# A change to a kernel

A Trainium2 kernel in Tile for eight cores. Each change is traced through the code before it is run; then its result is given, and at the end why.

## The inputs

From the reference program:

~~~python
D_MODEL = 1024
BATCH = 1
SEQ = 1024
DEPTH = 2
D_A = D_MODEL
CONV_W = 3
D_B = D_MODEL
DH_B = 128
G_B = D_B // DH_B
CHUNK = 128
D_C = D_MODEL
DH_C = 64
H_C = D_C // DH_C
QBLK = 128
IN_AB = 4 * D_A + 3 * D_B
IN_C = 4 * D_C
N_EVEN = (DEPTH + 1) // 2
N_ODD = DEPTH // 2
EPS = 1e-6
kernel_name = "hybrid_conv_sgmlp_stickbreak_adaln"
_drawn_inputs = setup_float32
def setup_float32(seed: int = 0) -> dict:
    key = jax.random.key(0)
    ks = jax.random.split(key, 16)
    def nrm(k, shape, scale):
        return jax.random.normal(k, shape, jnp.float32) * scale
    return {
        "x": nrm(ks[0], (BATCH, SEQ, D_MODEL), 1.0),
        "c": nrm(ks[1], (BATCH, D_MODEL), 1.0),
        "ln_g": 1.0 + nrm(ks[2], (DEPTH, D_MODEL), 0.1),
        "ada_w": nrm(ks[3], (DEPTH, D_MODEL, 3 * D_MODEL), D_MODEL ** -0.5),
        "ada_b": nrm(ks[4], (DEPTH, 3 * D_MODEL), 0.1),
        "w_in_ab": nrm(ks[5], (N_EVEN, D_MODEL, IN_AB), D_MODEL ** -0.5),
        "conv_w": nrm(ks[6], (N_EVEN, CONV_W, D_A), CONV_W ** -0.5),
        "sg_norm": 1.0 + nrm(ks[7], (N_EVEN, G_B, DH_B), 0.1),
        "sg_w": nrm(ks[8], (N_EVEN, G_B, CHUNK, CHUNK), CHUNK ** -0.5),
        "sg_b": 1.0 + nrm(ks[9], (N_EVEN, G_B, CHUNK), 0.1),
        "w_out_ab": nrm(ks[10], (N_EVEN, D_A + D_B, D_MODEL), (D_A + D_B) ** -0.5),
        "w_in_c": nrm(ks[11], (N_ODD, D_MODEL, IN_C), D_MODEL ** -0.5),
        "q_norm": 1.0 + nrm(ks[12], (N_ODD, DH_C), 0.1),
        "k_norm": 1.0 + nrm(ks[13], (N_ODD, DH_C), 0.1),
        "w_out_c": nrm(ks[14], (N_ODD, D_C, D_MODEL), D_C ** -0.5),
    }
def setup_float32(seed=0):
    import zlib
    import numpy as np
    out = dict(_drawn_inputs(seed))
    spreads = {}
    factors = {'q_norm': 5.259, 'k_norm': 4.702}
    for name, (base, spread) in spreads.items():
        noise = np.random.default_rng([zlib.crc32(name.encode()), seed]).standard_normal(out[name].shape)
        drawn = base * np.exp(spread * noise) if base else spread * noise
        out[name] = __import__('jax').numpy.asarray(drawn.astype(out[name].dtype))
    for name, factor in factors.items():
        out[name] = (out[name] * factor).astype(out[name].dtype)
    return out
def setup_inputs():
    return {k: jnp.asarray(v).astype(jnp.bfloat16) for k, v in setup_float32(0).items()}
~~~

## The kernel

This version passes the check below.

~~~python
from concourse import bass, mybir
dt = mybir.dt
AF = mybir.ActivationFunctionType
ALU = mybir.AluOpType
ET = mybir.EngineType
BF, FP = dt.bfloat16, dt.float32
S8 = ("core_a", "core_b", "hbm")
GROUPS = [list(range(8))]
EPS = 1e-6
NEG = -60000.0
D = 1024
HT = 512
OT = 64
LNEXP = "natural_log_exp_and_others"
def input_shard_spec():
    return {
        "ada_w": (None, None, S8),
        "ada_b": (None, S8),
        "conv_w": (None, None, S8),
        "sg_norm": (None, S8, None),
        "sg_w": (None, S8, None, None),
        "sg_b": (None, S8, None),
    }
def kernel(tc, ins, outs):
    nc = tc.nc
    out = outs[0]
    pe, act, dve, pool, sp = nc.tensor, nc.scalar, nc.vector, nc.gpsimd, nc.sync
    x = ins["x"][0]
    def after(i, j, sync=True):
        cls = mybir.DependencyClass.Sync if sync else mybir.DependencyClass.NoSync
        tc.add_manual_dep(i.ins, j.ins.name, mybir.DependencyInfo(cls, mybir.DependencyReason.DATA), reason="order")
    with tc.sbuf_pool(name="sb", bufs=1) as sb, tc.sbuf_pool(name="wk", bufs=3) as wk, tc.psum_pool(
        name="ps", bufs=1
    ) as ps, tc.manual_schedule(engines={ET.PE, ET.Activation, ET.DVE}):
        def pair(name, dtype=FP):
            return ps.tile([128, 2, HT], dtype, name=name, tag="pp", bufs=3)
        def obank(name, shape=(128, HT)):
            return ps.tile(list(shape), FP, name=name, tag="o", bufs=1)
        def misc(shape, dtype, name):
            return ps.tile(shape, dtype, name=name, tag="misc", bufs=1)
        def allgather(dst, src, pat, stream, kw="repeat"):
            with tc.collective(replica_groups=GROUPS, shared_outs=[dst], sems=1, stream=stream) as cc:
                (r,) = cc.sems
                inc = cc.remote_dma_broadcast_einops(dst, src, remote_sem=r, **{kw: pat})
                cc.wait_inc(r, inc, acquire=[dst])
        last = [None]
        def load(dst, src, gate=None):
            i = sp.dma_start(out=dst, in_=src)
            if last[0] is not None:
                after(i, last[0], sync=False)
            if gate is not None:
                after(i, gate)
            last[0] = i
            return i
        rows = sb.tile([30, 128], BF, name="rows")
        rows2 = sb.tile([5, 128], BF, name="rows2")
        act.dma_start(out=rows[0:8, :], in_=ins["c"][0].rearrange("(k p) -> k p", p=128))
        act.dma_start(out=rows[8:24, :], in_=ins["ln_g"].rearrange("l (k p) -> (l k) p", p=128))
        act.dma_start(out=rows[24:30, :], in_=ins["ada_b"].rearrange("l (k p) -> (l k) p", p=128))
        ada = [sb.tile([128, 8, 384], BF, name="ada0", tag="ada")]
        adav = ins["ada_w"].rearrange("l (k p) c -> l p k c", p=128)
        pid = sp.partition_id()
        xo = sb.tile([128, D], BF, name="xo")
        xov = x.rearrange("(c r i) d -> r c i d", c=4, r=8)[bass.ds(pid, 1)]
        for c in range(4):
            load(xo[32 * c : 32 * c + 32, :], xov[:, c, :, :].rearrange("o i d -> (o i) d"))
        load(ada[0][:], adav[0])
        w0 = [sb.tile([128, 8, 128], BF, name=f"w0_{j}", tag=f"w0_{j}") for j in range(7)]
        w0v = ins["w_in_ab"][0].rearrange("(k p) (j r c) -> j p k r c", p=128, j=7, r=8)
        w1 = [sb.tile([128, 8, 128], BF, name=f"w1_{j}") for j in range(4)]
        w1v = ins["w_in_c"][0].rearrange("(k p) (j r c) -> j p k r c", p=128, j=4, r=8)
        def load_slice(w, v, j, gate=None):
            return load(w[j][:], v[j][:, :, bass.ds(pid, 1), :].rearrange("p k o c -> p k (o c)"), gate)
        JB, JC, JX, JZ, JU, JV, JG = range(7)
        QJ, KJ, VJ, ZJ = range(4)
        load_slice(w0, w0v, JZ)
        load_slice(w0, w0v, JG)
        load(rows2[0:3, :], ins["conv_w"][0])
        for i, nm in ((3, "q_norm"), (4, "k_norm")):
            for h in range(2):
                load(rows2[i : i + 1, h * 64 : h * 64 + 64], ins[nm][:, :])
        sgw = sb.tile([128, 128], BF, name="sgw")
        load(sgw[:], ins["sg_w"][0, 0])
        sgn = sb.tile([128, 128], BF, name="sgn")
        pool.memset(sgn[:], 0.0)
        load(sgn[0:1, :], ins["sg_norm"][0])
        sgb = sb.tile([128, 128], BF, name="sgb")
        pool.memset(sgb[:], 0.0)
        load(sgb[0:1, :], ins["sg_b"][0])
        def const(name, v):
            t = sb.tile([128, 128], BF, name=name)
            pool.memset(t[:], v)
            return t
        ones = const("ones", 1.0)
        ident = sb.tile([128, 128], BF, name="ident")
        pool.affine_select(ident[:], ones[:], [[-1, 128]], ALU.is_equal, 0.0, base=0, channel_multiplier=1)
        mhalf = sb.tile([128, 4], FP, name="mhalf")
        pool.memset(mhalf[:], -0.5)
        epst = sb.tile([128, 1], FP, name="epst")
        pool.memset(epst[:], EPS)
        ssq = wk.tile([128, 1], FP, name="ssq")
        junk = wk.tile([128, D], BF, name="junk", tag="b1k", bufs=5)
        act.activation(junk[:], xo[:], AF.Square, accum_out=ssq[:])
        pt = misc([128, 30], BF, "pt")
        pe.transpose(pt[:], rows[:], ident[0:30, 0:30])
        wz = sb.tile([128, HT], BF, name="wz")
        dve.memset(wz[:], 0.0)
        warm = pair("warm")
        def warmup(n):
            for i in range(n):
                pe.matmul(warm[:, i % 2, :], ident[:], wz[:], start=True, stop=True)
        warmup(11)
        colv = sb.tile([128, 30], FP, name="colv")
        dve.tensor_copy(colv[:], pt[:])
        cact = sb.tile([128, 8], BF, name="cact")
        act.activation(cact[:], colv[:, 0:8], AF.Silu)
        ms = wk.tile([128, 1], FP, name="ms")
        dve.tensor_scalar(ms[:], ssq[:], 1.0 / D, EPS, ALU.mult, ALU.add)
        rs = wk.tile([128, 1], FP, name="rs")
        pool.tensor_tensor(rs[:], ms[:], mhalf[:, 0:1], ALU.pow)
        xhat = wk.tile([128, D], BF, name="xhat", tag="b1k", bufs=5)
        dve.tensor_scalar(xhat[:], xo[:], rs[:], None, ALU.mult)
        px = pair("px", BF)
        pxv = px[:].rearrange("p a b -> p (a b)").rearrange("p (k t) -> p k t", k=8)
        po = pair("po", BF)
        pov = po[:].rearrange("p a b -> p (a b)").rearrange("p (k t) -> p k t", k=8)
        xhT = [sb.tile([128, 8, n], BF, name=f"xhT{h}") for h, n in enumerate((32, 32, OT))]
        def mod_matvec(l):
            pm = misc([128, 3], FP, f"pm{l}")
            for b in range(3):
                for k in range(8):
                    pe.matmul(pm[:, b : b + 1], ada[l][:, k, b * 128 : b * 128 + 128], cact[:, k : k + 1], start=k == 0, stop=k == 7)
            mm = sb.tile([128, 3], FP, name=f"modm{l}")
            i = dve.tensor_tensor(mm[:], pm[:], colv[:, 24 + 3 * l : 27 + 3 * l], ALU.add)
            ma = sb.tile([128, 8, 3], FP, name=f"moda{l}")
            allgather(ma[:], mm[:], "R p f -> S p R f", f"mod{l}")
            return ma, i
        def mod_finish(l, ma):
            mv = sb.tile([128, 24], FP, name=f"modv{l}")
            i = dve.tensor_copy(mv[:], ma[:].rearrange("p r b -> p (r b)"))
            a = sb.tile([128, 8], FP, name=f"a{l}")
            dve.scalar_tensor_tensor(a[:], mv[:, 8:16], 1.0, colv[:, 8 + 8 * l : 16 + 8 * l], ALU.add, ALU.mult)
            return a, mv[:, 0:8], mv[:, 16:24], i
        ma0, mm0 = mod_matvec(0)
        for k in range(8):
            pe.transpose(pxv[:, k, :], xhat[:, k * 128 : k * 128 + 128], ident[:])
        xq = [sb.tile([128, 8, 8, 32], BF, name=f"xq{c}", tag=("xg0", "xq1")[c]) for c in range(2)]
        xg = {1: sb.tile([128, 8, 8, OT], BF, name="xg1", tag="xg1")}
        for c in range(2):
            dve.tensor_copy(xhT[c][:], pxv[:, :, 32 * c : 32 * c + 32])
            allgather(xq[c][:], xhT[c][:], "R p k f -> S p R k f", f"xa{c}")
        for k in range(8):
            pe.transpose(pov[:, k, :], xo[:, k * 128 : k * 128 + 128], ident[:])
        xoT = sb.tile([128, 8, 128], BF, name="xoT")
        act.copy(xoT[:], pov)
        a0, shift0, gate0, mv0 = mod_finish(0, ma0)
        pt2 = misc([128, 5], BF, "pt2")
        pe.transpose(pt2[:], rows2[:], ident[0:5, 0:5])
        colw = sb.tile([128, 5], FP, name="colw")
        dve.tensor_copy(colw[:], pt2[:])
        gq = sb.tile([128, 1], FP, name="gq")
        dve.tensor_scalar(gq[:], colw[:, 3:4], 0.125, None, ALU.mult)
        gk = colw[:, 4:5]
        warmup(3)
        pw = misc([128, 128], BF, "pw")
        pe.transpose(pw[:], sgw[:], ident[:])
        wT0 = sb.tile([128, 128], BF, name="wT0")
        dve.tensor_copy(wT0[:], pw[:])
        wT = sb.tile([128, 128], BF, name="wT")
        pool.affine_select(wT[:], wT0[:], [[1, 128]], ALU.is_ge, 0.0, base=0, channel_multiplier=-1)
        warmup(3)
        pn = misc([128, 128], FP, "pn")
        pe.matmul(pn[:], ones[:], sgn[:], start=True, stop=True)
        nbc = sb.tile([128, 128], FP, name="nbc")
        dve.tensor_copy(nbc[:], pn[:])
        warmup(4)
        for j in (JC, JX, JV, JB, JU):
            load_slice(w0, w0v, j, mv0)
        hist = [mv0, mv0]
        ada.append(sb.tile([128, 8, 384], BF, name="ada1", tag="ada"))
        def paced(dst, src):
            hist.append(load(dst, src, hist[-2]))
        wo = [sb.tile([128, 8, D], BF, name=f"wo{i}", tag=f"wo{i}") for i in range(2)]
        wov = ins["w_out_ab"][0].rearrange("(b k p) c -> b p k c", p=128, b=2)
        for c in range(2):
            cs = slice(c * HT, c * HT + HT)
            for b in range(2):
                for i in range(2):
                    paced(wo[b][:, 4 * i : 4 * i + 4, cs], wov[b][:, 4 * i : 4 * i + 4, cs])
            if c == 1:
                paced(ada[1][:], adav[1])
        for j in (QJ, KJ):
            hist.append(load_slice(w1, w1v, j, hist[-2]))
        negones = const("negones", -1.0)
        blk = const("blk", 0.0)
        zeros = const("zeros", 0.0)
        big = const("big", 1e38)
        amask = sb.tile([128, 128], BF, name="amask")
        lmask = sb.tile([128, 128], BF, name="lmask")
        negtri = sb.tile([128, 128], BF, name="negtri")
        pool.affine_select(negtri[:], negones[:], [[-1, 128]], ALU.is_ge, 0.0, base=0, channel_multiplier=1)
        pool.affine_select(amask[:], zeros[:], [[1, 128]], ALU.is_gt, NEG, base=0, channel_multiplier=-1)
        pool.affine_select(lmask[:], big[:], [[1, 128]], ALU.is_gt, 0.0, base=0, channel_multiplier=-1)
        pool.memset(blk[0:64, 0:64], 1.0)
        pool.memset(blk[64:128, 64:128], 1.0)
        pc = sb.tile([128, 2 + D], BF, name="pc")
        pool.memset(pc[:, 0:2], 0.0)
        kT = sb.tile([128, D], BF, name="kT")
        vn1 = sb.tile([128, 8, 128], BF, name="vn1")
        vT = sb.tile([128, 1 + D], BF, name="vT")
        pool.memset(vT[:, 0:1], 0.0)
        h0T = [sb.tile([128, 2, 2, HT], BF, name=f"h0T{k}", tag=f"h0T{k}") for k in range(4)]
        def nat(ap):
            return ap.rearrange("p r (c i) -> p c r i", c=2)
        def mod0(dst, src, k, on_act=False):
            if on_act:
                act.activation(dst, src, AF.Identity, bias=shift0[:, k : k + 1], scale=a0[:, k : k + 1])
                return
            dve.tensor_scalar(dst, src, a0[:, k : k + 1], shift0[:, k : k + 1], ALU.mult, ALU.add)
        def modulate_a(c):
            for k in range(8):
                dst = h0T[k // 2][:, k % 2, 0, 256 * c : 256 * c + 256].rearrange("p (r i) -> p r i", r=8)
                mod0(dst, xq[c][:, :, k, :], k, k % 3 == 2)
        def modulate_b():
            for k in range(8):
                dst = h0T[k // 2][:, k % 2, 1, :].rearrange("p (c r i) -> p c r i", c=2, r=8)
                mod0(dst, nat(xg[1][:, :, k, :]), k)
        def proj0(h, j, o):
            for k in range(8):
                pe.matmul(o, w0[j][:, k, :], h0T[k // 2][:, k % 2, h, :], start=k == 0, stop=k == 7)
        ym = [sb.tile([128, 8, 2, 2, 32], BF, name=f"ym{h}") for h in range(2)]
        ya = [sb.tile([128, 8, 2, OT], BF, name=f"ya{h}") for h in range(2)]
        def own(ap):
            return ap.rearrange("p (c r i) -> p c r i", c=2, r=8)
        def yview(h, b):
            return ym[h][:, :, b, :, :].rearrange("p r c i -> p c r i")
        def t512(name):
            return wk.tile([128, HT], BF, name=name, tag="t512", bufs=7)
        def gates(h):
            b = pair("zg")
            n = 2 if h == 0 else 1
            for c in range(n):
                t = slice(c * HT // n, (c + 1) * HT // n)
                for i, j in enumerate((JZ, JG)):
                    for k in range(8):
                        pe.matmul(b[:, i, t], w0[j][:, k, :], h0T[k // 2][:, k % 2, h, t], start=k == 0, stop=k == 7)
            s = wk.tile([128, 2, HT], BF, name="szg", tag="b1k", bufs=5)
            act.activation(s[:], b[:], AF.Silu)
            return s
        def conv(h, s):
            b = pair("cx")
            proj0(h, JC, b[:, 0, :])
            proj0(h, JX, b[:, 1, :])
            acs = t512("acs")
            act.copy(acs[:], b[:, 0, :])
            t0 = 2 + h * HT
            dve.tensor_tensor(pc[:, t0 : t0 + HT], b[:, 1, :], acs[:], ALU.mult)
            c0 = t512("c0")
            dve.tensor_scalar(c0[:], pc[:, t0 : t0 + HT], colw[:, 2:3], None, ALU.mult)
            c1 = t512("c1")
            dve.scalar_tensor_tensor(c1[:], pc[:, t0 - 1 : t0 - 1 + HT], colw[:, 1:2], c0[:], ALU.mult, ALU.add)
            c2 = t512("c2")
            dve.scalar_tensor_tensor(c2[:], pc[:, t0 - 2 : t0 - 2 + HT], colw[:, 0:1], c1[:], ALU.mult, ALU.add)
            c3 = t512("c3")
            dve.tensor_tensor(c3[:], c2[:], s[:, 0, :], ALU.mult)
            return c3
        def vproj(h):
            b = vmm(h)
            return vpost(b)
        def vmm(h, mid=None):
            b = pair("vs")
            for i in range(4):
                if i == 2 and mid:
                    mid()
                for k in range(8):
                    pe.matmul(
                        b[:, 0, i * 128 : i * 128 + 128], h0T[k // 2][:, k % 2, h, i * 128 : i * 128 + 128], w0[JV][:, k, :],
                        start=k == 0, stop=k == 7,
                    )
            return b
        pows = []
        def vpost(b, ln=False):
            vss = wk.tile([128, 4], FP, name="vss")
            for i in range(4):
                vj = wk.tile([128, 128], BF, name="vj")
                act.activation(vj[:], b[:, 0, i * 128 : i * 128 + 128], AF.Square, accum_out=vss[:, i : i + 1])
            if ln:
                vl = wk.tile([128, 4], FP, name="vl")
                act.activation(vl[:], vss[:], AF.Ln, bias=epst[:], scale=1.0 / 128)
                vrs = wk.tile([128, 4], FP, name="vrs")
                act.activation(vrs[:], vl[:], AF.Exp, scale=-0.5)
                return vscale(b, vrs)
            vms = wk.tile([128, 4], FP, name="vms")
            dve.tensor_scalar(vms[:], vss[:], 1.0 / 128, EPS, ALU.mult, ALU.add)
            vrs = wk.tile([128, 4], FP, name="vrs")
            pows.append(pool.tensor_tensor(vrs[:], vms[:], mhalf[:], ALU.pow))
            return vscale(b, vrs)
        def vscale(b, vrs):
            vn = wk.tile([128, HT], BF, name="vn", bufs=2)
            for i in range(4):
                dve.scalar_tensor_tensor(
                    vn[:, i * 128 : i * 128 + 128], b[:, 0, i * 128 : i * 128 + 128], vrs[:, i : i + 1], nbc[:], ALU.mult, ALU.mult
                )
            return b, vn
        def buproj_mm(h):
            b = pair("bu")
            proj0(h, JB, b[:, 0, :])
            proj0(h, JU, b[:, 1, :])
            return b
        def buproj(h, s, c3):
            return bupost(h, buproj_mm(h), s, c3)
        def bupost(h, b, s, c3):
            dve.tensor_tensor(yview(h, 0), own(b[:, 0, :]), own(c3[:]), ALU.mult)
            ub = t512("ub")
            dve.tensor_tensor(ub[:], b[:, 1, :], s[:, 1, :], ALU.mult)
            return ub
        def spatial(h, b, vn, ub):
            for i in range(4):
                o = b[:, 1, i * 128 : i * 128 + 128]
                pe.matmul(o, vn[:, i * 128 : i * 128 + 128], wT[:], start=True, stop=False)
                pe.matmul(o, ones[:], sgb[:], start=False, stop=True)
            dve.tensor_tensor(yview(h, 1), own(b[:, 1, :]), own(ub[:]), ALU.mult)
            allgather(
                ya[h][:].rearrange("p r b i -> p r (b i)"),
                ym[h][:].rearrange("p r b c i -> p r (b c i)"),
                "R p S f -> S p R f",
                f"y{h}",
                kw="rearrange",
            )
        modulate_a(0)
        modulate_a(1)
        sA = gates(0)
        act.copy(xhT[2][:], pxv[:, :, OT:128])
        allgather(xg[1][:], xhT[2][:], "R p k f -> S p R k f", "xa2")
        c3A = conv(0, sA)
        bA, vnA = vproj(0)
        modulate_b()
        ubA = buproj(0, sA, c3A)
        spatial(0, bA, vnA, ubA)
        sB = gates(1)
        c3B = conv(1, sB)
        x1T = [sb.tile([128, 8, OT], FP, name=f"x1T{h}") for h in range(2)]
        xg1 = [sb.tile([128, 8, 8, OT], BF, name=f"xh{h}", tag=f"xg{h}") for h in range(2)]
        def bc(v):
            return v.unsqueeze(2).broadcast_to([128, 8, OT])
        evac = {}
        def out0(h, between=None):
            sq = wk.tile([128, 8, OT], BF, name="sq", tag="o64", bufs=4)
            for half in range(2):
                if half == 1 and between:
                    between()
                b = obank("o0", (128, 4, OT)) if half == 0 else misc([128, 4, OT], FP, "o0b")
                for ct in range(4):
                    for k in range(16):
                        c = (4 * half + ct) * 128
                        pe.matmul(b[:, ct, :], wo[k // 8][:, k % 8, c : c + 128], ya[h][:, k % 8, k // 8, :], start=k == 0, stop=k == 15)
                hs = slice(4 * half, 4 * half + 4)
                for ct in range(4):
                    c = 4 * half + ct
                    evac[half] = dve.scalar_tensor_tensor(
                        x1T[h][:, c, :], b[:, ct, :], gate0[:, c : c + 1], xoT[:, c, h * OT : h * OT + OT], ALU.mult, ALU.add
                    )
                act.activation(sq[:, hs, :], x1T[h][:, hs, :], AF.Square)
            return sq
        def rstd1(sq):
            pss = misc([128, OT], FP, "pss")
            for ct in range(8):
                pe.matmul(pss[:], ones[:], sq[:, ct, :], start=ct == 0, stop=ct == 7)
            lnm = wk.tile([128, OT], FP, name="lnm", bufs=2)
            act.activation(lnm[:], pss[:], AF.Ln, bias=epst[:], scale=1.0 / D)
            rstd = wk.tile([128, OT], FP, name="rstd", bufs=2)
            act.activation(rstd[:], lnm[:], AF.Exp, scale=-0.5)
            return rstd[:].unsqueeze(1).broadcast_to([128, 8, OT])
        def f64(name):
            return wk.tile([128, 8, OT], FP, name=name, tag="f1k", bufs=4)
        def share1(h, h1):
            allgather(xg1[h][:], h1[:], "R p k f -> S p R k f", f"xb{h}")
        def split1(h, gate):
            hi = wk.tile([128, 8, OT], BF, name="hi", tag="o64", bufs=4)
            after(pool.tensor_copy(hi[:], x1T[h][:]), gate)
            lo = wk.tile([128, 8, OT], BF, name="lo", tag="o64", bufs=4)
            pool.tensor_tensor(lo[:], x1T[h][:], hi[:], ALU.subtract)
            return hi, lo
        def natural1(h, hl, b, eng):
            for cc in range(2):
                for s2 in range(2):
                    for n, v in enumerate(hl):
                        for q in range(4):
                            pe.matmul(
                                b[32 * q : 32 * q + 32, cc, s2 * 128 : s2 * 128 + 128], v[:, 2 * q + s2, 32 * cc : 32 * cc + 32], ident[:],
                                start=n == 0, stop=n == 1,
                            )
            eng(x1n[h][:], b)
        def gate_natural(gate):
            gd = wk.tile([128, 8, 128], BF, name="gd", tag="b1k", bufs=5)
            i = pool.tensor_tensor(
                gd[:], ident[:].unsqueeze(1).broadcast_to([128, 8, 128]), gate1.unsqueeze(2).broadcast_to([128, 8, 128]), ALU.mult
            )
            after(i, gate)
            return gd
        def gate_natural_mm(gd):
            b = misc([128, 256], FP, "gnp")
            for s2 in range(2):
                for q in range(4):
                    pe.matmul(
                        b[32 * q : 32 * q + 32, s2 * 128 : s2 * 128 + 128], ones[:, 0:32], gd[:, 2 * q + s2, :], start=True, stop=True
                    )
            act.copy(gnat[:], b[:])
        gnat = sb.tile([128, 256], FP, name="gnat")
        x1n = [sb.tile([128, 2, 256], FP, name=f"x1n{h}") for h in range(2)]
        qT = [sb.tile([128, HT], BF, name=f"qT{h}") for h in range(2)]
        zT = [None, None]
        zsp = [sb.tile([128, HT], FP, name=f"zsp{h}") for h in range(2)]
        def proj1(h, j, o, ks=range(8)):
            for k in ks:
                pe.matmul(own(o), w1[j][:, k, :], nat(xg1[h][:, :, k, :]), start=k == 0, stop=k == 7)
        def qksquare(b):
            s = wk.tile([128, 2, HT], BF, name="qsq", tag="b1k", bufs=5)
            act.activation(s[:], b[:], AF.Square)
            return s
        def qkstat1(s, r, t, m=None):
            m = misc([128, HT], FP, "qss1")[:] if m is None else m
            pe.matmul(m, blk[:], s[:, t, :], start=True, stop=True)
            act.activation(r[:, t, :], m, AF.Ln, bias=epst[:], scale=1.0 / 64)
            act.activation(r[:, t, :], r[:, t, :], AF.Exp, scale=-0.5)
        def qapply(h, b, r):
            return dve.scalar_tensor_tensor(qT[h][:], b[:, 0, :], gq[:], r[:, 0, :], ALU.mult, ALU.mult)
        def kapply(h, b, r):
            return dve.scalar_tensor_tensor(kT[:, h * HT : h * HT + HT], b[:, 1, :], gk, r[:, 1, :], ALU.mult, ALU.mult)
        def vcopy(h, b, on_act=False):
            t = 1 + h * HT
            (act.copy if on_act else dve.tensor_copy)(vT[:, t : t + HT], b)
            dv = t512("dv")
            dve.tensor_tensor(dv[:], vT[:, t - 1 : t - 1 + HT], vT[:, t : t + HT], ALU.subtract)
            return dv
        def vtrans(h, dv, t=None):
            t = misc([128, HT], BF, "vtp") if t is None else t
            for i in range(4):
                pe.transpose(t[:, i * 128 : i * 128 + 128], dv[:, i * 128 : i * 128 + 128], ident[:])
            dve.tensor_copy(vn1[:, 4 * h : 4 * h + 4, :], t[:].rearrange("p (i c) -> p i c", c=128))
        Lb, St = {}, {}
        lpair = {}
        def c0f(h, j):
            return max(0, 128 * j - HT * h)
        def score(h, j):
            nb = 4 * (h + 1)
            a = c0f(h, j)
            z = pair("z")
            for hd in range(2):
                p = slice(64 * hd, 64 * hd + 64)
                pe.matmul(z[:, hd, a:], kT[p, j * 128 : j * 128 + 128], qT[h][p, a:], start=True, stop=True)
            if j % 2:
                lpair[j // 2] = (
                    sb.tile([128, 2, 2, HT], BF, name=f"la{j}") if h == 0 else sb.tile([128, 2, 2, HT], BF, name=f"lb{j}", tag=f"h0T{j // 2}")
                )
            lb = lpair[j // 2][:, j % 2]
            act.activation(lb[:, :, a:], z[:, :, a:], AF.Softplus)
            if j >= 4 * h:
                d = lb[:, :, a : a + 128]
                dve.tensor_tensor(d, d, lmask[:].unsqueeze(1).broadcast_to([128, 2, 128]), ALU.min)
            Lb[h, j] = lb
            if j < nb - 1:
                b1, b2 = c0f(h, j + 1), min(HT, c0f(h, j + 2))
                up = Lb[h, j + 1]
                if j + 1 == nb - 1:
                    St[h, j] = up
                else:
                    s = sb.tile([128, 2, HT], BF, name=f"s{h}{j}", **(dict(tag=f"w0_{j}") if h else {}))
                    if b2 > b1:
                        dve.tensor_copy(s[:, :, b1:b2], up[:, :, b1:b2])
                    dve.tensor_tensor(s[:, :, b2:], up[:, :, b2:], St[h, j + 1][:, :, b2:], ALU.add)
                    St[h, j] = s
        def zsoft(h, b, on_act=False):
            zT[h] = sb.tile([128, HT], BF, name=f"zT{h}", tag="zT")
            act.activation(zsp[h][:], b, AF.Softplus, scale=-1.0)
            (act.copy if on_act else dve.tensor_copy)(zT[h][:], b)
        zs = {}
        def zgate(h):
            sig = t512("sig")
            act.activation(sig[:], zsp[h][:], AF.Exp, scale=-1.0)
            t = wk.tile([128, HT], BF, name="zs", bufs=2)
            dve.tensor_tensor(t[:], zT[h][:], sig[:], ALU.mult)
            zs[h] = t
        def weights(h, i, hds):
            I = 4 * h + i
            nj = I + 1
            q = slice(i * 128, i * 128 + 128)
            g = pair("arg")
            gf = g[:].rearrange("p a b -> p (a b)")
            w = wk.tile([128, 2, HT], BF, name="w", tag="b1k", bufs=5)
            wf = w[:].rearrange("p a b -> p (a b)")
            res = []
            for n, hd in enumerate(hds):
                base = n * HT
                for j in range(nj):
                    o = gf[:, base + j * 128 : base + j * 128 + 128]
                    pe.matmul(o, negtri[:], Lb[h, j][:, hd, q], start=True, stop=False)
                    if j < I:
                        pe.matmul(o, negones[:], St[h, j][:, hd, q], start=False, stop=True)
                    else:
                        pe.matmul(o, ident[:], amask[:], start=False, stop=True)
                    res.append((hd, j, wf[:, base + j * 128 : base + j * 128 + 128]))
            if len(hds) == 2:
                act.activation(w[:, :, 0 : nj * 128], g[:, :, 0 : nj * 128], AF.Exp)
            else:
                act.activation(wf[:, 0 : nj * 128], gf[:, 0 : nj * 128], AF.Exp)
            return h, i, nj, res
        def boundary(h):
            o = obank(f"o{h}")
            pe.matmul(o[:], ident[:], vT[:, h * HT : h * HT + HT], start=True, stop=False, skip_group_check=True)
            return o
        def values(o, *sts):
            todo = sorted(((j, hd, w, st[1], st[2]) for st in sts for hd, j, w in st[3]), key=lambda t: t[:2])
            for j, hd, w, i, nj in todo:
                p = slice(64 * hd, 64 * hd + 64)
                pe.matmul(o[p, i * 128 : i * 128 + 128], vn1[:, j, p], w, start=False, stop=j == nj - 1, skip_group_check=True)
        late = {}
        def load_late(gate):
            late["woc"] = woc = sb.tile([128, 8, D], BF, name="woc", tag="wo0")
            late["fa"] = sb.tile([128, 8 * D], BF, name="fa", tag="wo1")
            v = ins["w_out_c"][0].rearrange("(k p) c -> p k c", p=128)
            for i in range(4):
                hist.append(load(woc[:, 2 * i : 2 * i + 2, :], v[:, 2 * i : 2 * i + 2, :], gate if i < 2 else hist[-2]))
        def exchange(o, h, cs):
            n = 32 * len(cs)
            m = sb.tile([128, 8, n], BF, name=f"ozm{cs[0]}")
            g = sb.tile([128, 8, n], BF, name=f"oza{cs[0]}")
            q = slice((cs[0] - 2 * h) * 256, (cs[-1] + 1 - 2 * h) * 256)
            sh = dict(c=len(cs), r=8)
            dve.tensor_tensor(
                m[:].rearrange("p r (c i) -> p c r i", c=len(cs)),
                o[:, q].rearrange("p (c r i) -> p c r i", **sh),
                zs[h][:, q].rearrange("p (c r i) -> p c r i", **sh),
                ALU.mult,
            )
            allgather(g[:], m[:], "R p S f -> S p R f", f"o{cs[0]}", kw="rearrange")
            return g
        def out1(cs, g, b=None):
            n = len(cs)
            b = misc([128, n, 256], FP, "o1") if b is None else b
            for cc in range(n):
                for k in range(8):
                    for q in range(4):
                        pe.matmul(
                            b[32 * q : 32 * q + 32, cc, :], g[:, k, 32 * cc : 32 * cc + 32], late["woc"][:, k, 256 * q : 256 * q + 256],
                            start=k == 0, stop=k == 7,
                        )
            return b
        def emit(cs, b):
            n, h = len(cs), cs[0] // 2
            t = wk.tile([128, n, 256], FP, name="x2t", tag="x2t", bufs=2)
            dve.tensor_tensor(t[:], b[:], gnat[:].unsqueeze(1).broadcast_to([128, n, 256]), ALU.mult)
            f = wk.tile([128, n, 256], BF, name="fin", tag="fin", bufs=2)
            eng = pool if h == 0 else dve
            c0 = cs[0] - 2 * h
            eng.tensor_tensor(f[:], t[:], x1n[h][:, c0 : c0 + n, :], ALU.add)
            o0 = cs[0] * 2048
            fa = late["fa"][:, o0 : o0 + n * 2048].rearrange("p (r f) -> p r f", r=8)
            allgather(fa, f[:].rearrange("p c d -> p (c d)"), "R p f -> S p R f", f"f{cs[0]}")
            for i, c in enumerate(cs):
                for q in range(4):
                    (act if q % 2 and c == 3 else sp).dma_start(
                        out=out[0, c * 256 : c * 256 + 256, 256 * q : 256 * q + 256].rearrange("(r i) d -> i r d", i=32),
                        in_=fa[32 * q : 32 * q + 32, :, 256 * i : 256 * i + 256],
                    )
        ma1 = []
        act.preload_act_table_set(LNEXP)
        sq0 = out0(0)
        rbs = []
        def late_mod():
            ma1.append(mod_matvec(1)[0])
            rbs.append(rstd1(sq0))
        vB = vmm(1, late_mod)
        pb = pair("bu")
        xr = f64("xr")
        dve.tensor_tensor(xr[:], x1T[0][:], rbs[0], ALU.mult)
        m1 = mod_finish(1, ma1[0])
        a1, shift1, gate1 = m1[:3]
        h1 = wk.tile([128, 8, OT], BF, name="h1", tag="o64", bufs=4)
        dve.tensor_tensor(xr[:], xr[:], bc(a1[:]), ALU.mult)
        g1 = dve.tensor_tensor(h1[:], xr[:], bc(shift1), ALU.add)
        share1(0, h1)
        proj0(1, JB, pb[:, 0, :])
        proj0(1, JU, pb[:, 1, :])
        bB, vnB = vpost(vB, True)
        ubB = bupost(1, pb, sB, c3B)
        spatial(1, bB, vnB, ubB)
        bA = pair("qk")
        proj1(0, QJ, bA[:, 0, :])
        sqA = wk.tile([128, 2, HT], BF, name="qsqA", tag="b1k", bufs=5)
        rA = wk.tile([128, 2, HT], FP, name="qrsA", tag="f1k", bufs=4)
        act.activation(sqA[:, 0, :], bA[:, 0, :], AF.Square)
        mA = pair("qss")
        def qfirst():
            qkstat1(sqA, rA, 0, mA[:, 0, :])
        sq1 = out0(1, qfirst)
        for j in (VJ, ZJ):
            hist.append(load_slice(w1, w1v, j, evac[0]))
        xa = f64("xa")
        gx = dve.tensor_tensor(xa[:], x1T[1][:], bc(a1[:]), ALU.mult)
        hl0 = split1(0, evac[0])
        gd = gate_natural(evac[0])
        proj1(0, KJ, bA[:, 1, :])
        rb = rstd1(sq1)
        xr = f64("xr")
        dve.tensor_tensor(xr[:], xa[:], rb, ALU.mult)
        h1 = wk.tile([128, 8, OT], BF, name="h1", tag="o64", bufs=4)
        dve.tensor_tensor(h1[:], xr[:], bc(shift1), ALU.add)
        share1(1, h1)
        hl = split1(1, gx)
        act.activation(sqA[:, 1, :], bA[:, 1, :], AF.Square)
        vz = pair("vz")[:, 0, :]
        proj1(0, VJ, vz, range(4))
        qkstat1(sqA, rA, 1, mA[:, 1, :])
        proj1(0, VJ, vz, range(4, 8))
        qapply(0, bA, rA)
        load_late(kapply(0, bA, rA))
        gate_natural_mm(gd)
        natural1(0, hl0, ps.tile([128, 2, 256], FP, name="xnp", tag="o", bufs=1)[:], act.copy)
        bz = misc([128, HT], FP, "bz")[:]
        proj1(0, ZJ, bz)
        vt = vcopy(0, vz)
        score(0, 3)
        vtrans(0, vt, ps.tile([128, HT], BF, name="vtp", tag="o", bufs=1))
        zsoft(0, bz, True)
        score(0, 2)
        natural1(1, hl, ps.tile([128, 2, 256], FP, name="xnp1", tag="o", bufs=1)[:], act.copy)
        score(0, 1)
        bB = pair("qk")
        proj1(1, QJ, bB[:, 0, :])
        score(0, 0)
        proj1(1, KJ, bB[:, 1, :])
        act.preload_act_table_set(LNEXP)
        zgate(0)
        sqB = qksquare(bB)
        rB = wk.tile([128, 2, HT], FP, name="qrsB", tag="f1k", bufs=4)
        oA = boundary(0)
        w0_ = weights(0, 0, (0, 1))
        qkstat1(sqB, rB, 0)
        w1_ = weights(0, 1, (0, 1))
        qapply(1, bB, rB)
        qkstat1(sqB, rB, 1)
        values(oA, w0_)
        kapply(1, bB, rB)
        w2_ = weights(0, 2, (0, 1))
        values(oA, w1_)
        w3_ = weights(0, 3, (0, 1))
        values(oA, w2_)
        bv = misc([128, HT], FP, "bv")
        score(1, 7)
        score(1, 6)
        proj1(1, VJ, bv[:])
        values(oA, w3_)
        gA = exchange(oA, 0, (0, 1))
        score(1, 5)
        vt = vcopy(1, bv[:], True)
        score(1, 4)
        bz = obank("bz")
        proj1(1, ZJ, bz[:], range(4))
        score(1, 3)
        proj1(1, ZJ, bz[:], range(4, 8))
        zsoft(1, bz[:])
        vtrans(1, vt)
        score(1, 2)
        score(1, 1)
        score(1, 0)
        b1 = out1((0, 1), gA)
        act.preload_act_table_set(LNEXP)
        st = {}
        for i in range(4):
            for hd in range(2):
                st[i, hd] = weights(1, i, (hd,))
                if (i, hd) == (0, 0):
                    emit((0, 1), b1)
                if (i, hd) == (2, 0):
                    zgate(1)
                if (i, hd) == (0, 1):
                    oB = boundary(1)
            if i:
                values(oB, st[i - 1, 0], st[i - 1, 1])
            if i == 2:
                gB = exchange(oB, 1, (2,))
        b2 = out1((2,), gB)
        values(oB, st[3, 0], st[3, 1])
        gC = exchange(oB, 1, (3,))
        emit((2,), b2)
        b3 = out1((3,), gC)
        emit((3,), b3)
~~~

## The check

Each version is built for the chip and then run in the instruction-level simulator with its race detector on. The run must end, and the outputs must be finite and agree with the reference within bounds. A version can fail by a data race, a semaphore race, a deadlock, NaN or inf, wrong values, a read of memory that it has not written, or a refusal by the build. The simulator fills memory that was never written with NaN and refuses most reads of bytes that still belong to an earlier tile. Tile gives a tile its slot at its first write; tiles of one tag take their slots in the order in which the code first writes them, while other ready work may be reordered; a deadlock over slots is found when the kernel is built.

## Change 1, to the kernel above

~~~diff
--- before.py
+++ after.py
@@ -32,8 +32,12 @@
     with tc.sbuf_pool(name="sb", bufs=1) as sb, tc.sbuf_pool(name="wk", bufs=3) as wk, tc.psum_pool(
         name="ps", bufs=1
     ) as ps, tc.manual_schedule(engines={ET.PE, ET.Activation, ET.DVE}):
-        def pair(name, dtype=FP):
-            return ps.tile([128, 2, HT], dtype, name=name, tag="pp", bufs=3)
+        turn = [0]
+        def pair(name, dtype=FP, slot=None):
+            if slot is None:
+                slot = turn[0] % 3
+            turn[0] = slot + 1
+            return ps.tile([128, 2, HT], dtype, name=name, tag=f"pp{slot}", bufs=1)
         def obank(name, shape=(128, HT)):
             return ps.tile(list(shape), FP, name=name, tag="o", bufs=1)
         def misc(shape, dtype, name):
@@ -340,7 +344,8 @@
         sB = gates(1)
         c3B = conv(1, sB)
         x1T = [sb.tile([128, 8, OT], FP, name=f"x1T{h}") for h in range(2)]
-        xg1 = [sb.tile([128, 8, 8, OT], BF, name=f"xh{h}", tag=f"xg{h}") for h in range(2)]
+        xg1 = sb.tile([128, 8, 8, OT], BF, name="xh0", tag="xg0")
+        xg2 = sb.tile([128, 2, 8, 8, 32], BF, name="xh1", tag="xg1")
         def bc(v):
             return v.unsqueeze(2).broadcast_to([128, 8, OT])
         evac = {}
@@ -373,8 +378,6 @@
             return rstd[:].unsqueeze(1).broadcast_to([128, 8, OT])
         def f64(name):
             return wk.tile([128, 8, OT], FP, name=name, tag="f1k", bufs=4)
-        def share1(h, h1):
-            allgather(xg1[h][:], h1[:], "R p k f -> S p R k f", f"xb{h}")
         def split1(h, gate):
             hi = wk.tile([128, 8, OT], BF, name="hi", tag="o64", bufs=4)
             after(pool.tensor_copy(hi[:], x1T[h][:]), gate)
@@ -405,7 +408,7 @@
                     pe.matmul(
                         b[32 * q : 32 * q + 32, s2 * 128 : s2 * 128 + 128], ones[:, 0:32], gd[:, 2 * q + s2, :], start=True, stop=True
                     )
-            act.copy(gnat[:], b[:])
+            dve.tensor_copy(gnat[:], b[:])
         gnat = sb.tile([128, 256], FP, name="gnat")
         x1n = [sb.tile([128, 2, 256], FP, name=f"x1n{h}") for h in range(2)]
         qT = [sb.tile([128, HT], BF, name=f"qT{h}") for h in range(2)]
@@ -413,7 +416,11 @@
         zsp = [sb.tile([128, HT], FP, name=f"zsp{h}") for h in range(2)]
         def proj1(h, j, o, ks=range(8)):
             for k in ks:
-                pe.matmul(own(o), w1[j][:, k, :], nat(xg1[h][:, :, k, :]), start=k == 0, stop=k == 7)
+                t = nat(xg1[:, :, k, :]) if h == 0 else xg2[:, :, :, k, :]
+                pe.matmul(own(o), w1[j][:, k, :], t, start=k == 0, stop=k == 7)
+        def proj1c(c, j, o):
+            for k in range(8):
+                pe.matmul(o[:, 256 * c : 256 * c + 256], w1[j][:, k, :], xg2[:, c, :, k, :], start=k == 0, stop=k == 7)
         def qksquare(b):
             s = wk.tile([128, 2, HT], BF, name="qsq", tag="b1k", bufs=5)
             act.activation(s[:], b[:], AF.Square)
@@ -442,10 +449,10 @@
         lpair = {}
         def c0f(h, j):
             return max(0, 128 * j - HT * h)
-        def score(h, j):
+        def score(h, j, slot=None):
             nb = 4 * (h + 1)
             a = c0f(h, j)
-            z = pair("z")
+            z = pair("z", slot=slot)
             for hd in range(2):
                 p = slice(64 * hd, 64 * hd + 64)
                 pe.matmul(z[:, hd, a:], kT[p, j * 128 : j * 128 + 128], qT[h][p, a:], start=True, stop=True)
@@ -470,10 +477,10 @@
                         dve.tensor_copy(s[:, :, b1:b2], up[:, :, b1:b2])
                     dve.tensor_tensor(s[:, :, b2:], up[:, :, b2:], St[h, j + 1][:, :, b2:], ALU.add)
                     St[h, j] = s
-        def zsoft(h, b, on_act=False):
+        def zsoft(h, b):
             zT[h] = sb.tile([128, HT], BF, name=f"zT{h}", tag="zT")
             act.activation(zsp[h][:], b, AF.Softplus, scale=-1.0)
-            (act.copy if on_act else dve.tensor_copy)(zT[h][:], b)
+            dve.tensor_copy(zT[h][:], b)
         zs = {}
         def zgate(h):
             sig = t512("sig")
@@ -481,11 +488,11 @@
             t = wk.tile([128, HT], BF, name="zs", bufs=2)
             dve.tensor_tensor(t[:], zT[h][:], sig[:], ALU.mult)
             zs[h] = t
-        def weights(h, i, hds):
+        def weights(h, i, hds, slot=None):
             I = 4 * h + i
             nj = I + 1
             q = slice(i * 128, i * 128 + 128)
-            g = pair("arg")
+            g = pair("arg", slot=slot)
             gf = g[:].rearrange("p a b -> p (a b)")
             w = wk.tile([128, 2, HT], BF, name="w", tag="b1k", bufs=5)
             wf = w[:].rearrange("p a b -> p (a b)")
@@ -579,7 +586,7 @@
         h1 = wk.tile([128, 8, OT], BF, name="h1", tag="o64", bufs=4)
         dve.tensor_tensor(xr[:], xr[:], bc(a1[:]), ALU.mult)
         g1 = dve.tensor_tensor(h1[:], xr[:], bc(shift1), ALU.add)
-        share1(0, h1)
+        allgather(xg1[:], h1[:], "R p k f -> S p R k f", "xb0")
         proj0(1, JB, pb[:, 0, :])
         proj0(1, JU, pb[:, 1, :])
         bB, vnB = vpost(vB, True)
@@ -597,85 +604,94 @@
         for j in (VJ, ZJ):
             hist.append(load_slice(w1, w1v, j, evac[0]))
         xa = f64("xa")
-        gx = dve.tensor_tensor(xa[:], x1T[1][:], bc(a1[:]), ALU.mult)
+        dve.tensor_tensor(xa[:], x1T[1][:], bc(a1[:]), ALU.mult)
         hl0 = split1(0, evac[0])
         gd = gate_natural(evac[0])
-        proj1(0, KJ, bA[:, 1, :])
+        proj1(0, KJ, bA[:, 1, :], range(5))
         rb = rstd1(sq1)
+        proj1(0, KJ, bA[:, 1, :], range(5, 8))
         xr = f64("xr")
-        dve.tensor_tensor(xr[:], xa[:], rb, ALU.mult)
-        h1 = wk.tile([128, 8, OT], BF, name="h1", tag="o64", bufs=4)
-        dve.tensor_tensor(h1[:], xr[:], bc(shift1), ALU.add)
-        share1(1, h1)
+        for c in range(2):
+            t = slice(32 * c, 32 * c + 32)
+            dve.tensor_tensor(xr[:, :, t], xa[:, :, t], rb[:, :, t], ALU.mult)
+            h1c = wk.tile([128, 8, 32], BF, name="h1c", bufs=2)
+            gx = dve.tensor_tensor(h1c[:], xr[:, :, t], bc(shift1)[:, :, t], ALU.add)
+            allgather(xg2[:, c], h1c[:], "R p k f -> S p R k f", f"xb1{c}")
         hl = split1(1, gx)
         act.activation(sqA[:, 1, :], bA[:, 1, :], AF.Square)
-        vz = pair("vz")[:, 0, :]
+        vz = pair("vz", slot=2)[:, 0, :]
         proj1(0, VJ, vz, range(4))
         qkstat1(sqA, rA, 1, mA[:, 1, :])
+        act.preload_act_table_set("softplus")
         proj1(0, VJ, vz, range(4, 8))
         qapply(0, bA, rA)
         load_late(kapply(0, bA, rA))
+        bz = misc([128, HT], FP, "bz")[:]
+        proj1(0, ZJ, bz, range(2))
+        score(0, 3, 1)
+        score(0, 2, 0)
+        vt = vcopy(0, vz)
+        proj1(0, ZJ, bz, range(2, 5))
+        score(0, 1, 2)
+        proj1(0, ZJ, bz, range(5, 8))
+        score(0, 0, 1)
+        zsoft(0, bz)
+        act.preload_act_table_set(LNEXP)
+        vtrans(0, vt, ps.tile([128, HT], BF, name="vtp", tag="o", bufs=1))
+        natural1(0, hl0, ps.tile([128, 2, 256], FP, name="xnp", tag="o", bufs=1)[:], dve.tensor_copy)
         gate_natural_mm(gd)
-        natural1(0, hl0, ps.tile([128, 2, 256], FP, name="xnp", tag="o", bufs=1)[:], act.copy)
-        bz = misc([128, HT], FP, "bz")[:]
-        proj1(0, ZJ, bz)
-        vt = vcopy(0, vz)
-        score(0, 3)
-        vtrans(0, vt, ps.tile([128, HT], BF, name="vtp", tag="o", bufs=1))
-        zsoft(0, bz, True)
-        score(0, 2)
-        natural1(1, hl, ps.tile([128, 2, 256], FP, name="xnp1", tag="o", bufs=1)[:], act.copy)
-        score(0, 1)
-        bB = pair("qk")
-        proj1(1, QJ, bB[:, 0, :])
-        score(0, 0)
-        proj1(1, KJ, bB[:, 1, :])
-        act.preload_act_table_set(LNEXP)
+        bB = pair("qk", slot=0)
+        proj1c(0, QJ, bB[:, 0, :])
+        proj1c(1, QJ, bB[:, 0, :])
+        natural1(1, hl, ps.tile([128, 2, 256], FP, name="xnp1", tag="o", bufs=1)[:], dve.tensor_copy)
+        sqB = wk.tile([128, 2, HT], BF, name="qsq", tag="b1k", bufs=5)
+        rB = wk.tile([128, 2, HT], FP, name="qrsB", tag="f1k", bufs=4)
+        act.activation(sqB[:, 0, :], bB[:, 0, :], AF.Square)
+        proj1(1, KJ, bB[:, 1, :], range(4))
+        qkstat1(sqB, rB, 0)
+        proj1(1, KJ, bB[:, 1, :], range(4, 8))
+        w0_ = weights(0, 0, (0, 1), 1)
+        act.activation(sqB[:, 1, :], bB[:, 1, :], AF.Square)
+        oA = boundary(0)
+        w1_ = weights(0, 1, (0, 1), 2)
+        qkstat1(sqB, rB, 1)
+        qapply(1, bB, rB)
+        kapply(1, bB, rB)
         zgate(0)
-        sqB = qksquare(bB)
-        rB = wk.tile([128, 2, HT], FP, name="qrsB", tag="f1k", bufs=4)
-        oA = boundary(0)
-        w0_ = weights(0, 0, (0, 1))
-        qkstat1(sqB, rB, 0)
-        w1_ = weights(0, 1, (0, 1))
-        qapply(1, bB, rB)
-        qkstat1(sqB, rB, 1)
-        values(oA, w0_)
-        kapply(1, bB, rB)
-        w2_ = weights(0, 2, (0, 1))
-        values(oA, w1_)
-        w3_ = weights(0, 3, (0, 1))
+        w2_ = weights(0, 2, (0, 1), 1)
+        values(oA, w0_, w1_)
+        w3_ = weights(0, 3, (0, 1), 2)
+        act.preload_act_table_set("softplus")
+        bv = misc([128, HT], FP, "bv")
+        proj1(1, VJ, bv[:])
+        score(1, 7, 0)
         values(oA, w2_)
-        bv = misc([128, HT], FP, "bv")
-        score(1, 7)
-        score(1, 6)
-        proj1(1, VJ, bv[:])
+        score(1, 6, 1)
         values(oA, w3_)
         gA = exchange(oA, 0, (0, 1))
-        score(1, 5)
-        vt = vcopy(1, bv[:], True)
-        score(1, 4)
+        score(1, 5, 2)
+        vt = vcopy(1, bv[:])
         bz = obank("bz")
         proj1(1, ZJ, bz[:], range(4))
+        score(1, 4)
+        proj1(1, ZJ, bz[:], range(4, 8))
         score(1, 3)
-        proj1(1, ZJ, bz[:], range(4, 8))
-        zsoft(1, bz[:])
         vtrans(1, vt)
         score(1, 2)
+        zsoft(1, bz[:])
         score(1, 1)
         score(1, 0)
+        act.preload_act_table_set(LNEXP)
         b1 = out1((0, 1), gA)
-        act.preload_act_table_set(LNEXP)
+        oB = boundary(1)
         st = {}
         for i in range(4):
             for hd in range(2):
                 st[i, hd] = weights(1, i, (hd,))
                 if (i, hd) == (0, 0):
                     emit((0, 1), b1)
-                if (i, hd) == (2, 0):
+                if (i, hd) == (1, 0):
                     zgate(1)
-                if (i, hd) == (0, 1):
-                    oB = boundary(1)
             if i:
                 values(oB, st[i - 1, 0], st[i - 1, 1])
             if i == 2:
~~~

### Trace

1. The hunks, in order.
 - `pair` drops tag "pp" with three buffers for tags pp0, pp1, pp2 with one buffer each, chosen by `turn` or by a `slot` argument.
 - The list `xg1` becomes tile `xg1` (tag xg0) and tile `xg2` [128,2,8,8,32] (tag xg1).
 - `share1` goes; its calls become allgathers: "xb0", then "xb10" and "xb11" in halves of 32 columns, through the new tag `h1c`.
 - `gnat` is evacuated by DVE.
 - `proj1` selects `xg1` or `xg2`; `proj1c` projects one 256-column half.
 - `score` and `weights` take a slot; `zsoft` always copies on DVE.
 - `proj1(0, KJ, ...)` is split 5 + 3 around `rstd1(sq1)`; `vz` gets slot 2.
 - The attention sequence is reordered, with table preloads of "softplus" and LNEXP; `oB = boundary(1)` moves before the loop, `zgate(1)` to (1, 0).

2. Slot arithmetic of `pair`. `slot = turn[0] % 3` and `turn[0] = slot + 1`, so calls without an argument rotate 0, 1, 2, 0. A tile is [128, 2, 512] fp32, 4 KiB or two banks per partition; three slots are six banks, with "o" and "misc" making eight, unchanged. Each tag has one buffer, so a tile gets its slot only after every access of the previous tile of that tag.

3. The rotation by hand, in execution order:
 - `warm` 0, `px` 1, `po` 2;
 - `gates(0)` 0, `conv(0)` 1, `vproj(0)` 2, `buproj(0)` 0;
 - `gates(1)` 1, `conv(1)` 2;
 - `out0(0)` uses only `obank` and `misc`;
 - `vB = vmm(1, late_mod)` 0; `late_mod` calls `mod_matvec` and `rstd1`, both on `misc`;
 - `pb = pair("bu")` 1;
 - `bA = pair("qk")` 2, leaving turn 3;
 - `mA = pair("qss")` 0, leaving turn 1;
 - `vz = pair("vz", slot=2)` takes 2.
 `bA` is the twelfth call and (12 - 1) % 3 = 2, so `bA` and `vz` share tag pp2.

4. Are the earlier reuses sound? `px` in slot 1 is last read by `act.copy(xhT[2][:], pxv[:, :, OT:128])`, written before `conv(0)`. `vs` of half 0 in slot 2 is last read in `spatial(0)`, before `conv(1)`. `vB` in slot 0 is last read in `spatial(1)`, before `qfirst` writes `mA`. Each earlier last read precedes the next first write in the code, so these close.

5. Is `bA` finished when `vz` is first written? The lines run: `act.activation(sqA[:, 1, :], bA[:, 1, :], AF.Square)`, then `proj1(0, VJ, vz, range(4))`, then `qkstat1(sqA, rA, 1, mA[:, 1, :])`, then `proj1(0, VJ, vz, range(4, 8))`, then `qapply(0, bA, rA)` and `kapply(0, bA, rA)`. Both applies read `bA`: `b[:, 0, :]` and `b[:, 1, :]`. So the release of `bA` from pp2 waits for `kapply`, written after the first matmul into `vz`.

6. Can `kapply` run before that matmul? It needs `r[:, 1, :]`, which ACT makes with Ln and Exp from `m`, that is `mA[:, 1, :]`. That region is written by `pe.matmul(m, blk[:], s[:, t, :], ...)` inside `qkstat1(sqA, rA, 1, ...)`. This matmul stands on PE after the four `VJ` matmuls. `tc.manual_schedule(engines={ET.PE, ET.Activation, ET.DVE})` keeps PE in written order, so it cannot be moved forward. The Trainium skill's TensorE page also states that matmuls start and complete in program order.

7. The cycle is therefore: first `VJ` matmul waits for slot pp2; pp2 waits for `kapply`; `kapply` waits for `rA[:, 1, :]`; that waits for the `blk` matmul; the `blk` matmul stands behind the `VJ` matmul on PE. Could a spare slot break it? Tag pp2 has `bufs=1`, and slot 1, whose `pb` was finished in `spatial(1)`'s predecessors, carries another tag. Under the old single tag with three buffers, `vz` would have taken a free buffer, without waiting for `bA`. Nothing printed breaks the new cycle.

8. Later slots, briefly. `score(0, 3, 1)` follows `pb` in slot 1, `score(0, 2, 0)` follows `mA`, and `score(0, 1, 2)` follows `vcopy(0, vz)`. `score(0, 0, 1)` follows the softplus of `score(0, 3)`. `bB` in 0 follows `score(0, 2)`; `w0_` in 1, `w1_` in 2, `w2_` in 1 and `w3_` in 2 each follow an earlier Exp or softplus. `score(1, 7, 0)` comes after `kapply(1, bB, rB)`. `score(1, 4)` starts from turn 3 and takes 0. No second cycle appears here.

9. The split exchange. `xg2` is 2·8·8·32·2 = 8192 bytes per partition, equal to the old [8,8,64] bf16 tile, so tag xg1 keeps its size. Its halves `xg2[:, c]` are written by two allgathers on separate streams; `proj1c(0, ...)` reads half 0 and `proj1c(1, ...)` half 1. `xg2[:, :, :, k, :]` has order c, r, i, as `own(o)` has, so the tokens agree. Output columns 256c to 256c + 255 of bank 0 of `bB` are disjoint, so the second `start` leaves the finished half's data alone.

10. Other operands. `gnat` and the `natural1` copies move from ACT to DVE, both of which may read PSUM. In `zsoft`, ACT reads the bank and then DVE does, and Tile serializes two engines on one bank. `rb` and `bc(shift1)` are sliced along their last axis within 64. `oB = boundary(1)` reuses "o" after `zsoft(1, bz[:])` has read it. These give no earlier fault.

11. Weighing. The pp2 cycle rests on fixed PE order and on a count of twelve calls; it does not depend on timing. It should be met when slots are assigned, before any value is computed. The forecast is a deadlock over slot pp2 between `bA` and `vz`.

Verdict before the run: it deadlocks (chance of passing: 4 in 100).

### Result

The version deadlocked.

~~~text
concourse.bass_interp.DeadlockException: Deadlock detected!
Tile vz_1067 (needed by I-1068, InstMatmult from kernel.py::420) is waiting for a slot of tag 'pp2' of pool 'ps' (bufs=1); all of that tag's slots are held by qk_857.
If the tiles on a line above must be live at the same time, raise bufs= for their tag or give some of them another tag.
Core 0, ins I-1069, InstMatmult from kernel.py::420 deadlocked waiting for instruction I-1068, InstMatmult from kernel.py::420 to start in instruction I-1069
Core 0, ins I-1070, InstMatmult from kernel.py::420 deadlocked waiting for instruction I-1069, InstMatmult from kernel.py::420 to start in instruction I-1070
Core 0, ins I-1072, InstMatmult from kernel.py::430 deadlocked waiting for instruction I-1071, InstMatmult from kernel.py::420 to start in instruction I-1072
Core 0, ins I-1073, InstActivation from kernel.py::431 deadlocked waiting for instruction I-1072, InstMatmult from kernel.py::430 to complete in instruction I-1073
Core 0, ins I-1074, InstActivation from kernel.py::432 deadlocked waiting for instruction I-1073, InstActivation from kernel.py::431 to complete in instruction I-1074
Core 0, ins I-1075, InstLoadActFuncSet from kernel.py::625 deadlocked waiting for instruction I-1074, InstActivation from kernel.py::432 to start in instruction I-1075
Core 0, ins I-1076, InstMatmult from kernel.py::420 deadlocked waiting for instruction I-1072, InstMatmult from kernel.py::430 to start in instruction I-1076
Core 0, ins I-1077, InstMatmult from kernel.py::420 deadlocked waiting for instruction I-1076, InstMatm
~~~

## Trying a fix

Steps 5 to 7 found it: `vz_1067`, needed by I-1068, wants tag pp2, held by `qk_857`, which is `bA`. The `blk` matmul I-1072 stands behind. `vz` must take pp1, left by `pb`; the h = 0 scores exchange slots 1 and 2 accordingly.

~~~diff
--- before.py
+++ after.py
@@ -620,5 +620,5 @@
         hl = split1(1, gx)
         act.activation(sqA[:, 1, :], bA[:, 1, :], AF.Square)
-        vz = pair("vz", slot=2)[:, 0, :]
+        vz = pair("vz", slot=1)[:, 0, :]
         proj1(0, VJ, vz, range(4))
         qkstat1(sqA, rA, 1, mA[:, 1, :])
@@ -629,11 +629,11 @@
         bz = misc([128, HT], FP, "bz")[:]
         proj1(0, ZJ, bz, range(2))
-        score(0, 3, 1)
+        score(0, 3, 2)
         score(0, 2, 0)
         vt = vcopy(0, vz)
         proj1(0, ZJ, bz, range(2, 5))
-        score(0, 1, 2)
+        score(0, 1, 1)
         proj1(0, ZJ, bz, range(5, 8))
-        score(0, 0, 1)
+        score(0, 0, 2)
         zsoft(0, bz)
         act.preload_act_table_set(LNEXP)
~~~

The last reads of `pb`, in `bupost`, precede `vz`. `score(0, 3, 2)` follows `kapply(0, bA, rA)`, `score(0, 1, 1)` follows `vcopy(0, vz)`, and `score(0, 0, 2)` follows the softplus of `score(0, 3, 2)`. Both later weights find a score already read. PSUM stays at eight banks. The remaining risk is a fault hidden by the deadlock, in the two halves of `xg2` or the table preloads; neither shows one on paper. Chance of passing: 86 in 100.

The patched version passed the check.

The run confirms that moving `vz` to pp1 and exchanging slots 1 and 2 among the h = 0 scores cures the deadlock; it exposed no second fault in the `xg2` halves or the preloads, and was not made on a chip. No part of the change is given up. With `vz` left in slot 2, writing `qkstat1(sqA, rA, 1, mA[:, 1, :])` before the first `VJ` matmuls should also break the cycle, but this is untested, and `vz` would then still wait for both applies.

## Why change 1 failed

The deciding rule is that a tile of a one-buffer tag waits for every access of the tag's previous tile, and no such access may depend on work the same in-order engine runs after the new tile's first write. It comes from `bufs=1` in the new `pair`, from `tc.manual_schedule` and from the message. Before the change one tag with three buffers let `vz` take a buffer that was free, not the one `bA` held.

On a chip. The build stops while the instructions are being ordered, so no program exists and nothing reaches a chip.

The trace in hindsight. Steps 3, 5 and 6 hold and decided it. The cycle was met over slots, as step 11 forecast. The slot walk in step 8 was made on the failing numbering, which never got past `vz`. In the patched version `vz` follows `pb` in slot 1, `score(0, 3, 2)` follows `bA`, `score(0, 1, 1)` follows `vcopy(0, vz)`, and `score(0, 0, 2)` follows the softplus of `score(0, 3, 2)`; the later slot numbers are unchanged. The split exchange of step 9 and the operands of step 10 are also unchanged there, and its pass settles those doubts for the check.

To carry over. When a tag with several buffers is split into one-buffer tags chosen by rotation and by hand-written slot numbers, count every rotating call up to the first fixed number, and go on from each fixed number where the rotation resumes. Then check that no access of the previous holder stands behind the new tile's first write on an in-order engine, or depends on work that does; here that engine is PE.
